# A change to a kernel

A Trainium2 kernel in raw Bass. Each change is traced through the code before it is run; then its result is given, and at the end why.

## The inputs

From the reference program:

~~~python
D_MODEL = 2048
BATCH = 1
SEQ = 512
DEPTH = 1
HEAD_DIM = 64
ATTN_GROUPS = ((128, 1), (512, 4), (2048, 16))
N_ATTN_GROUPS = len(ATTN_GROUPS)
ATTN_HEADS_PER_GROUP = 8
ATTN_HEADS = N_ATTN_GROUPS * ATTN_HEADS_PER_GROUP
ATTN_WIDTH = ATTN_HEADS * HEAD_DIM
ATTN_OUT_WIDTH = ATTN_HEADS_PER_GROUP * HEAD_DIM
ALIBI_MAX_BIAS = 8.0
RWKV_HEADS = 16
RWKV_WIDTH = RWKV_HEADS * HEAD_DIM
DECAY_LORA = 64
ICLR_LORA = 64
GATE_LORA = 160
N_DIRS = 2
N_BRANCHES = 2
RWKV_IN_WIDTH = 3 * RWKV_WIDTH + DECAY_LORA + ICLR_LORA + GATE_LORA
IN_WIDTH = 3 * ATTN_WIDTH + RWKV_IN_WIDTH + N_BRANCHES * D_MODEL
FFN_HIDDEN = -(-8 * D_MODEL // (3 * 256)) * 256
RMS_EPS = 1e-6
GN_EPS = 64e-5
L2_EPS = 1e-12
NEG_INF = -1e30
kernel_name = 'hybrid_dilated_attn_rwkv7_swiglu'
_drawn_inputs = setup_inputs
def setup_inputs(seed: int = 0) -> dict:
    key = jax.random.key(seed)
    ks = jax.random.split(key, 26)
    f32 = jnp.float32
    def nrm(k, shape, scale):
        return jax.random.normal(k, shape, f32) * scale
    L, C = DEPTH, RWKV_WIDTH
    ramp = jnp.linspace(-6.0, -1.0, C, dtype=f32)
    return {
        'x': nrm(ks[0], (BATCH, SEQ, D_MODEL), 1.0),
        'norm1_w': 1.0 + nrm(ks[1], (L, D_MODEL), 0.05),
        'w_in': nrm(ks[2], (L, D_MODEL, IN_WIDTH), D_MODEL ** -0.5),
        'b_gate': nrm(ks[3], (L, N_BRANCHES, D_MODEL), 0.1),
        'q_norm_w': 1.0 + nrm(ks[4], (L, HEAD_DIM), 0.05),
        'k_norm_w': 1.0 + nrm(ks[5], (L, HEAD_DIM), 0.05),
        'shift_mu_prev': jax.random.uniform(ks[6], (L, RWKV_IN_WIDTH), f32, 0.0, 0.5),
        'shift_mu_next': jax.random.uniform(ks[7], (L, RWKV_IN_WIDTH), f32, 0.0, 0.5),
        'decay_w0': ramp + nrm(ks[8], (L, N_DIRS, C), 0.1),
        'decay_w2': nrm(ks[9], (L, N_DIRS, DECAY_LORA, C), 0.5 * DECAY_LORA ** -0.5),
        'iclr_a0': nrm(ks[10], (L, N_DIRS, C), 0.1),
        'iclr_a2': nrm(ks[11], (L, N_DIRS, ICLR_LORA, C), 0.5 * ICLR_LORA ** -0.5),
        'gate_g2': nrm(ks[12], (L, GATE_LORA, C), GATE_LORA ** -0.5),
        'k_k': 0.85 + nrm(ks[13], (L, C), 0.05),
        'k_a': 1.0 + nrm(ks[14], (L, C), 0.05),
        'r_k': nrm(ks[15], (L, RWKV_HEADS, HEAD_DIM), 0.1),
        'ln_x_w': 1.0 + nrm(ks[16], (L, C), 0.05),
        'ln_x_b': nrm(ks[17], (L, C), 0.02),
        'w_branch_attn': nrm(ks[18], (L, ATTN_OUT_WIDTH, D_MODEL), ATTN_OUT_WIDTH ** -0.5),
        'w_branch_rwkv': nrm(ks[19], (L, C, D_MODEL), C ** -0.5),
        'w_out': nrm(ks[20], (L, D_MODEL, D_MODEL), D_MODEL ** -0.5),
        'norm2_w': 1.0 + nrm(ks[21], (L, D_MODEL), 0.05),
        'w_ffn_gate': nrm(ks[22], (L, D_MODEL, FFN_HIDDEN), D_MODEL ** -0.5),
        'w_ffn_up': nrm(ks[23], (L, D_MODEL, FFN_HIDDEN), D_MODEL ** -0.5),
        'w_ffn_down': nrm(ks[24], (L, FFN_HIDDEN, D_MODEL), FFN_HIDDEN ** -0.5),
    }
def setup_inputs(seed=0):
    import zlib
    import numpy as np
    out = dict(_drawn_inputs(seed))
    spreads = {}
    factors = {'b_gate': 4.112,
     'q_norm_w': 8.0,
     'k_norm_w': 8.0,
     'decay_w2': 4.689,
     'iclr_a0': 4.052,
     'k_k': 4.098,
     'k_a': 2.991,
     'ln_x_w': 3.573,
     'ln_x_b': 8.0}
    for name, (base, spread) in spreads.items():
        noise = np.random.default_rng([zlib.crc32(name.encode()), seed]).standard_normal(out[name].shape)
        drawn = base * np.exp(spread * noise) if base else spread * noise
        out[name] = __import__('jax').numpy.asarray(drawn.astype(out[name].dtype))
    for name, factor in factors.items():
        out[name] = (out[name] * factor).astype(out[name].dtype)
    return out
~~~

## The kernel

This version passes the check below. Parts that the changes do not touch are left out, as marked.

~~~python
from contextlib import ExitStack
import numpy as np
import concourse.bass as bass
from concourse import mybir
F32 = mybir.dt.float32
F32R = mybir.dt.float32r
ALU = mybir.AluOpType
ACT = mybir.ActivationFunctionType
AX = mybir.AxisListType
P = 128
SEQ, D_MODEL = 512, 2048
TT = SEQ // P
KD = D_MODEL // P
HEAD_DIM = 64
# ... lines 15 to 18 left out
RW = 1024
NPAIR = RW // P
# ... lines 21 to 30 left out
ROW_ATTN, ROW_RKV = 0, 3 * ATTN_WIDTH
ROW_SW = ROW_RKV + 3 * RW
ROW_IC = ROW_SW + 2 * RW
ROW_GATE = ROW_IC + 2 * RW
ROW_MIX = ROW_GATE + RW
ROW_KK = ROW_MIX + 2 * D_MODEL
ROW_BONUS = ROW_KK + RW
ROW_END = ROW_BONUS + RW
CH = 64
NCH = SEQ // CH
NQ = 4
HALF = 32
PARAMS = {}
# ... lines 44 to 51 left out
N_PARAM_A = PARAMS["w0"][0]
# ... lines 53 to 55 left out
def two_faced(nc, ctx, name, shape):
    with nc.sbuf_tensor(name + "_rounded", shape, F32R) as rounded:
        pass
    return rounded, ctx.enter_context(nc.sbuf_tensor(name + "_plain", shape, F32))
def weight_stream(nc, ctx, g, tag=""):
    g.w_raw = [ctx.enter_context(nc.sbuf_tensor(f"w_raw{s}{tag}", [P, KD, P], F32)) for s in range(2)]
    g.w_hi = [ctx.enter_context(nc.sbuf_tensor(f"w_hi{s}{tag}", [P, KD, P], F32R)) for s in range(2)]
    g.w_lo = [ctx.enter_context(nc.sbuf_tensor(f"w_lo{s}{tag}", [P, KD, P], F32R)) for s in range(2)]
    g.w_landed = [nc.alloc_semaphore(f"w_landed{s}{tag}") for s in range(2)]
    g.w_hi_ready = nc.alloc_semaphore(f"w_hi_ready{tag}")
    g.w_lo_ready = nc.alloc_semaphore(f"w_lo_ready{tag}")
    g.w_used = nc.alloc_semaphore(f"w_used{tag}")
# ... lines 68 to 72 left out
        self.slot, self.loads = c % 2, loads
    def count(self, back=0):
        return self.outer * self.outer_per + self.it * self.per + (self.c - back + 1)
    def slot_count(self, back=0):
        return (self.outer * (8 * self.outer_per) + self.it * (8 * self.per)
                + 16 * ((self.c - back) // 2 + 1 + self.loads))
def load_slab(sp, g, n, parts):
    if n.c >= 2:
        sp.wait_ge(g.w_lo_ready, n.count(2))
    at = 0
    for i, (k, view) in enumerate(parts):
        ins = sp.dma_start(g.w_raw[n.slot][:, at:at + k, :], view)
# ... lines 85 to 98 left out
    ins = None
# ... lines 100 to 103 left out
        ins = pe.matmul(bank, wh, hi[:, ka, :], start=False, stop=stop and j == len(ks) - 1)
    return ins
def param(g, name, i=0, n=1):
    at = PARAMS[name][0] + i
# ... lines 108 to 158 left out
def phase_setup(nc, g, a, xt):
    with ExitStack() as ctx:
        sb = lambda n, s, d=F32: ctx.enter_context(nc.sbuf_tensor(n, s, d))
# ... lines 162 to 179 left out
        zeroed, const_ready, ssq_ready, ms_ready = sem("zeroed"), sem("const_ready"), sem("ssq_ready"), sem("ms_ready")
# ... lines 181 to 186 left out
        def rows(name, src, n, lo_row=0):
            at = PARAMS[name][0] + lo_row
            t, at = (rows_a, at) if at < N_PARAM_A else (rows_b, at - N_PARAM_A)
# ... lines 190 to 193 left out
        for nm, key in (("mu_prev", "shift_mu_prev"), ("mu_next", "shift_mu_next")):
            rows(nm, a[key][:, 0:26 * P].rearrange("l (k p) -> (l k) p", p=P), 26)
            at = PARAMS[nm][0] + 26
            row_loads.append((rows_a[at:at + 1, 0:32], a[key][:, 26 * P:26 * P + 32]))
        for nm, key in (("qn", "q_norm_w"), ("kn", "k_norm_w")):
            at = PARAMS[nm][0]
# ... lines 200 to 320 left out
def phase_project(nc, g, a, zt):
# ... lines 322 to 328 left out
    with ExitStack() as ctx:
        sb = lambda n, s, d=F32: ctx.enter_context(nc.sbuf_tensor(n, s, d))
# ... lines 331 to 359 left out
        with nc.Block() as block:
# ... lines 361 to 402 left out
            def _(act):
# ... lines 404 to 437 left out
                for base, n, _, _, norms, w in SECTIONS:
                    last = base + n == SEND
# ... lines 440 to 493 left out
            def _(dve):
# ... lines 495 to 517 left out
                def norm(base, i, j, norms, w, first):
# ... lines 519 to 531 left out
                    dve.scalar_tensor_tensor(out=out[st.slot][:, :], in0=raw[st.slot][:, :], scalar=param(g, w),
                                             in1=y[:, :], op0=ALU.mult, op1=ALU.mult).then_inc(g.out_ready, 1)
                def turn(base, i, norms, w, first=False):
                    for j in range(UN):
                        st = Step(base + j, i, UN)
                        drain(st, first and j < 2)
                        if not w:
                            slot_free(st)
                            dve.wait_ge(drained, st.count() - C0)
                            dve.tensor_copy(out[st.slot][:, :], raw[st.slot][:, :]).then_inc(g.out_ready, 1)
                        elif j:
                            norm(base, i, j - 1, norms, w, first and j - 1 < 2)
# ... lines 544 to 547 left out
                for base, n, _, _, norms, w in SECTIONS:
                    skip = 1 if base == C0 else 0
                    if skip:
                        turn(base, 0, norms, w, first=True)
                    with dve.Fori(0, n // UN - skip) as i:
                        turn(base + skip * UN, i, norms + skip * UN, w)
NUNIT = 2 * 2 * NCH
AHEAD = 4
NSET = AHEAD + 1
DECAY_SCALE = float(np.exp(np.float64(-0.5)))
N_SLAB = 3 * NPAIR
EARLY_GATES = 5
NGATE = 32 - EARLY_GATES
KH = KD // 2
RAW_RING, HI_RING = 5, 4
# ... lines 563 to 578 stand in the diff
    if not 0 <= n < NUNIT:
        return False
    return name not in ("ts", "st", "state") or (n // 2) % NCH < NCH - 1
def slot_counts(stages):
    counts, c = {}, 0
    for slot in SLOTS:
        for name, which in stages:
            n = unit_at(slot, which)
# ... lines 587 to 590 left out
PE_AT, DVE_AT, ACT_AT = (slot_counts(s) for s in (PE_SLOT, DVE_SLOT, ACT_SLOT))
def phase_scan(nc, g, a, zt, yt, nb, yb):
    w_in = a["w_in"].rearrange("l (k p) n -> (l p) k n", p=P)
    with ExitStack() as ctx:
        sb = lambda n, s, d=F32: ctx.enter_context(nc.sbuf_tensor(n, s, d))
# ... lines 596 to 598 left out
        gbank = [ctx.enter_context(nc.psum_tensor(f"gbank{b}", [P, SEQ], F32)) for b in range(2)]
        r_in, k_in, kk_in, sw_in, ic_in, v_in = (sb(n, [P, NQ, CH]) for n in ("r_in", "k_in", "kk_in", "sw_in", "ic_in", "v_in"))
        cum, ex, e_inv, b0 = (sb(n, [P, NQ, CH]) for n in ("cum", "ex", "e_inv", "b0"))
        e_in, e_ex = sw_in, ex
        a_bd, b_bd, k_bd, v_bd, ak_bd = (sb(n, [P, NQ, P]) for n in ("a_bd", "b_bd", "k_bd", "v_bd", "ak_bd"))
# ... lines 604 to 615 left out
        w_lo, w_raw = two_faced(nc, ctx, "gate_w", [P, RAW_RING * KH, P])
        w_hi = sb("gate_w_hi", [P, HI_RING * KH, P], F32R)
        gate = [sb(f"gate{i}", [P, SEQ]) for i in range(2)]
        b_in, bonus = sb("b_in", [P, 5, HS]), sb("bonus", [P, HS])
        made, taken_dve, taken_act = sem("scan_made"), sem("scan_taken_dve"), sem("scan_taken_act")
        zeroed, prep_chain, prep_ready = sem("scan_zeroed"), sem("prep_chain"), sem("prep_ready")
        landed, n_stored, y_stored = sem("in_landed"), sem("n_stored"), sem("y_stored")
# ... lines 623 to 626 left out
        w_landed = [sem(f"gate_w_landed{i}") for i in range(RAW_RING)]
        hi_ready, lo_ready, w_used, gate_taken = sem("gate_hi_ready"), sem("gate_lo_ready"), sem("gate_w_used"), sem("gate_taken")
        gate_stored = [sem(f"gate_stored{i}") for i in range(2)]
        b_landed, b_chain, b_summed, b_ready, b_stored = (sem(n) for n in ("b_landed", "b_chain", "b_summed", "b_ready", "b_stored"))
        N_ZERO = 5 + 2 + 2 + 2
        def place(n):
            it, s = divmod(n, 2)
            h, i = divmod(it, NCH)
            return s, h, (i * CH if s == 0 else SEQ - CH - i * CH)
        def ordered(t, s):
# ... lines 637 to 642 stand in the diff
            return w_hi[:, (h % HI_RING) * KH:(h % HI_RING + 1) * KH, :]
        with nc.Block() as block:
            @block.gpsimd
            def _(pool):
                for t in (a_bd, b_bd, k_bd, v_bd, ak_bd, w_bd, u_bd, *d_bd):
                    pool.memset(t[:, :, :], 0.0).then_inc(zeroed, 1)
                for t in low:
                    pool.memset(t[:, :, :], 0.0).then_inc(zeroed, 1)
                for it in range(NUNIT // 2):
# ... lines 652 to 654 left out
                    done = it * 61
                    pool.memset(m[:, :, :].rearrange("p i t -> p (i t)")[:, 0:HALF * HALF:HALF + 1], 1.0).then_inc(inv_chain, 1)
                    done += 1
                    for j in range(HALF - 2, 0, -1):
# ... lines 659 to 663 left out
                        pool.wait_ge(inv_chain, done + 1)
                        pool.tensor_tensor(m[:, 0:j, j + 1:HALF], m[:, 0:j, j + 1:HALF], st, ALU.add).then_inc(inv_chain, 1)
                        done += 2
                        pool.wait_ge(inv_chain, done)
                    pool.engine_nop().then_inc(inverted, 1)
            @block.sync
            def _(sp):
                def load(n):
                    s, h, at = place(n)
                    rows = lambda base: zt[base + h * (NQ * P):base + (h + 1) * (NQ * P), at:at + CH].rearrange("(q p) c -> p q c", p=P)
                    for dst, base in ((sw_in, ROW_SW + s * RW), (kk_in, ROW_KK), (ic_in, ROW_IC + s * RW), (k_in, ROW_RKV + RW),
                                      (r_in, ROW_RKV), (v_in, ROW_RKV + 2 * RW)):
                        sp.dma_start(dst[:, :, :], rows(base)).then_inc(landed, 16)
                def weights(h):
                    if h >= RAW_RING:
                        sp.wait_ge(w_used, h - RAW_RING + 1)
# ... lines 680 to 685 stand in the diff
                load(0)
                for h in range(1, 4):
# ... lines 688 to 696 stand in the diff
                        sp.dma_start(nb[it % 4, s].rearrange("q p t -> p q t"), n_sb[:, :, :]).then_inc(n_stored, 16)
                        if s == 1:
                            sp.wait_ge(n_stored, 16 * (v + 1))
                            if it >= 2:
                                sp.wait_ge(inv_stored[it % 2], 16 * (it // 2))
                            for z in S2:
                                src = nb[it % 4, z].rearrange("q (e i) t -> (q e) i t", e=2)
                                for hb in range(2):
# ... lines 705 to 721 stand in the diff
                        sp.dma_start(yb[it % 2], blocks[it % 2][:, :, :].rearrange("p i t -> p (i t)")).then_inc(inv_stored[it % 2], 16)
                        sp.wait_ge(inv_stored[it % 2], 16 * (it // 2 + 1))
                        for s in S2:
                            n = 2 * it + s
                            if n >= 2:
                                sp.wait_ge(made, PE_AT["x3", n - 2])
                            else:
                                sp.wait_ge(zeroed, N_ZERO)
                            for hb in range(2):
                                src = yb[it % 2, 8 * (2 * hb + s):8 * (2 * hb + s) + 8, :].rearrange("(q e) (i t) -> e i q t", e=2, t=HALF)
                                for e in range(2):
                                    at = CH * e + HALF * hb
                                    sp.dma_start(d_bd[s][at:at + HALF, :, at:at + HALF], src[e]).then_inc(d_landed[s], 16)
                            for e in range(2):
# ... lines 736 to 751 stand in the diff
                    sp.wait_ge(gate_stored[i], 16 * ((NGATE - i + 1) // 2))
            @block.scalar
            def _(act):
                def compact(dst, src, sem_taken):
                    act.copy(dst[0:CH, :, :], src[0:CH, :, 0:CH])
                    act.copy(dst[CH:P, :, :], src[CH:P, :, CH:P]).then_inc(sem_taken, 1)
                def spread(dst, src, sem_taken):
# ... lines 759 to 782 stand in the diff
                        if name == "x1":
                            act.wait_ge(made, PE_AT["x1", n])
                            act.copy(x1[:, :, :], bank[0][:, :, :]).then_inc(taken_act, 1)
                        elif name == "ta":
                            act.wait_ge(made, PE_AT["ta", n])
                            compact(xar[st][:, :, CH:P], bank[4], taken_act)
                        elif name == "tb":
                            act.wait_ge(made, PE_AT["tb", n])
                            compact(rb[st][:, :, CH:P], bank[5], taken_act)
                        elif name == "wx":
                            act.wait_ge(made, PE_AT["x3", n])
# ... lines 794 to 796 left out
                        elif name == "tk":
                            act.wait_ge(made, PE_AT["tk", n])
                            compact(rk[st][:, :, CH:P], bank[1], taken_act)
                        elif name == "tv":
                            act.wait_ge(made, PE_AT["tv", n])
                            act.copy(v_t[st][:, :, :], bank[4][:, :, :]).then_inc(taken_act, 1)
                        elif name == "exps":
                            act.wait_ge(taken_dve, DVE_AT["decays", n])
                            act.activation(g_end[n % (NSET + 1)][:, :], by_scan(cum, s)[:, :, CH - 1], ACT.Exp, scale=-DECAY_SCALE)
# ... lines 806 to 811 stand in the diff
                        elif name == "y":
                            act.wait_ge(made, PE_AT["yh", n])
                            if n >= 1:
                                act.wait_ge(y_stored, 16 * n)
# ... lines 816 to 822 stand in the diff
                strict = g.order[:, 0:1, :].broadcast_to([P, NQ, CH])
# ... lines 824 to 831 stand in the diff
                    ins = dve.tensor_tensor(raw_half(w_lo, h)[:, r, :], raw_half(w_raw, h)[:, r, :], hi_half(h)[:, r, :].bitcast(F32), ALU.subtract)
                    if q == 1:
                        ins.then_inc(lo_ready, 1)
                def bonus_terms(b):
                    def par(name):
                        return param(g, name, b // 2)
                    dve.wait_ge(b_landed, 80 * (b + 1))
                    dve.tensor_tensor(b_in[:, 3, :], b_in[:, 3, :], b_in[:, 4, :], ALU.add).then_inc(b_chain, 1)
                    dve.wait_ge(b_chain, 4 * b + 1)
                    dve.tensor_scalar(b_in[:, 3, :], b_in[:, 3, :], -2.0, par("k_a"), ALU.add, ALU.mult).then_inc(b_chain, 1)
                    dve.wait_ge(b_chain, 4 * b + 2)
                    dve.scalar_tensor_tensor(out=b_in[:, 3, :], in0=b_in[:, 3, :], scalar=2.0, in1=b_in[:, 1, :],
                                             op0=ALU.add, op1=ALU.mult).then_inc(b_chain, 1)
                    dve.wait_ge(b_chain, 4 * b + 3)
                    dve.scalar_tensor_tensor(out=b_in[:, 0, :], in0=b_in[:, 0, :], scalar=par("r_k"), in1=b_in[:, 3, :],
                                             op0=ALU.mult, op1=ALU.mult).then_inc(b_chain, 1)
                def bonus_out(b):
# ... lines 849 to 867 stand in the diff
                        h = n // (2 * NCH)
                        if name == "ab":
                            dve.wait_ge(made, PE_AT["ab", n])
# ... lines 871 to 874 left out
                        elif name == "xadd":
                            dve.wait_ge(made, PE_AT["lx", n])
                            dve.tensor_tensor(xar[st][:, :, 0:P], xar[st][:, :, 0:P], bank[2][:, :, :], ALU.add).then_inc(taken_dve, 1)
                        elif name == "ak":
                            dve.wait_ge(made, PE_AT["ak", n])
                            for e in range(2):
                                r = slice(CH * e, CH * e + CH)
                                dve.tensor_tensor(ak_bd[r, :, r], bank[3][r, :, 0:CH], strict[r], ALU.mult)
                            dve.tensor_tensor(rk[st][:, :, 0:CH], bank[3][:, :, CH:P], within, ALU.mult).then_inc(taken_dve, 1)
                        elif name == "decays":
                            links = 4 * n
                            dve.wait_ge(landed, 96 * (n + 1))
# ... lines 887 to 898 left out
                        elif name == "qg":
                            dve.wait_ge(made, PE_AT["qg", n])
                            dve.tensor_tensor(qg[:, :, 0:CH], xar[st][:, :, P:3 * CH], bank[2][:, :, 0:CH], ALU.add)
                            dve.tensor_tensor(qg[:, :, CH:P], eyes, bank[2][:, :, CH:P], ALU.add).then_inc(taken_dve, 1)
                        elif name == "operands":
                            dve.wait_ge(taken_act, ACT_AT["exps", n])
                            dve.wait_ge(prep_chain, 4 * n + 4)
                            if n >= 1:
                                dve.wait_ge(made, PE_AT["tv", n - 1])
# ... lines 908 to 910 left out
                            dve.scalar_tensor_tensor(out=t[:, :, CH:P], in0=ordered(kk_in, s), scalar=-1.0, in1=by_scan(e_ex, s),
                                                     op0=ALU.mult, op1=ALU.mult).then_inc(prep_ready, 1)
                            dve.tensor_tensor(t[:, :, P:3 * CH], ordered(r_in, s), by_scan(e_in, s), ALU.mult)
                            for e in range(2):
# ... lines 915 to 921 stand in the diff
                                ins = dve.tensor_copy(a_bd[r, :, r], t[r, :, CH:P])
                            ins.then_inc(taken_dve, 1)
                        elif name == "state":
# ... lines 925 to 945 stand in the diff
                    pe.matmul(o, wl, g.h_hi[:, k, :], start=k == 0, stop=False)
                    pe.matmul(o, wh, g.h_lo[:, k, :], start=False, stop=False)
                    ins = pe.matmul(o, wh, g.h_hi[:, k, :], start=False, stop=k == KD - 1)
                    if kk == KH - 1:
                        ins.then_inc(w_used, 1)
                def stage(name, n, s, st):
                    if name == "x1":
                        pe.wait_ge(d_landed[s], 96 * (n // 2 + 1))
                        pe.wait_ge(taken_act, ACT_AT["akv", n])
                        if n >= 1:
                            pe.wait_ge(taken_act, ACT_AT["st" if has_stage("st", n - 1) else "y", n - 1])
                        for q in Q:
                            ins = pe.matmul(bank[0][:, q, :], d_bd[s][:, q, :], xar[st][:, q, 0:P], start=True, stop=True)
                    elif name == "ab":
                        pe.wait_ge(taken_dve, DVE_AT["operands", n])
                        if n >= 1:
                            pe.wait_ge(taken_act, ACT_AT["tk", n - 1])
                        for q in Q:
                            ins = pe.matmul(bank[1][:, q, :], b_bd[:, q, :], xar[st][:, q, CH:3 * CH], start=True, stop=True)
                    elif name == "lx":
                        pe.wait_ge(taken_act, ACT_AT["x1", n])
# ... lines 967 to 970 left out
                    elif name == "ak":
                        if n >= 1:
                            pe.wait_ge(taken_act, ACT_AT["akv", n - 1])
# ... lines 974 to 979 left out
                    elif name == "ta":
                        if n >= 1:
                            pe.wait_ge(taken_act, ACT_AT["tv", n - 1])
                        for q in Q:
                            ins = pe.transpose(bank[4][:, q, :], a_bd[:, q, :], g.ident[:, :])
                    elif name == "tb":
                        before = [x for x in (n - AHEAD - 1, n - AHEAD - 2) if has_stage("state", x)]
                        if n >= 1:
                            pe.wait_ge(taken_act, ACT_AT["tb", n - 1])
# ... lines 989 to 992 left out
                    elif name == "qg":
                        pe.wait_ge(taken_act, ACT_AT["wx", n])
                        for q in Q:
                            ins = pe.matmul(bank[2][:, q, :], w_bd[:, q, :], rb[st][:, q, :], start=True, stop=True)
                    elif name == "tk":
                        pe.wait_ge(taken_dve, DVE_AT["ab", n])
# ... lines 999 to 1005 stand in the diff
                        first = (n // 2) % NCH == 0
                        pe.wait_ge(taken_act, ACT_AT["ux", n])
                        pe.wait_ge(taken_dve, DVE_AT["qg", n])
                        if not first:
                            pe.wait_ge(taken_dve, DVE_AT["state", n - 2])
                        for q in Q:
                            o = bank[0][:, q, :]
                            pe.matmul(o, v_t[st][:, q, :], rk[st][:, q, :], start=True, stop=False)
                            ins = pe.matmul(o, u_bd[:, q, :], rb[st][:, q, :], start=False, stop=first)
                            if not first:
                                ins = pe.matmul(o, state[s][:, q, :], qg[:, q, :], start=False, stop=True)
                    elif name == "akv":
                        pe.wait_ge(taken_dve, DVE_AT["ak", n])
                        pe.wait_ge(taken_act, ACT_AT["tv", n])
                        for q in Q:
                            ins = pe.matmul(bank[3][:, q, :], ak_bd[:, q, :], v_t[st][:, q, :], start=True, stop=True)
                    elif name == "ts":
                        pe.wait_ge(taken_act, ACT_AT["st", n])
                        if has_stage("tb", n + AHEAD):
                            pe.wait_ge(taken_act, ACT_AT["tb", n + AHEAD])
                        elif n >= 1 and has_stage("state", n - 1):
                            pe.wait_ge(taken_dve, DVE_AT["state", n - 1])
# ... lines 1028 to 1048 stand in the diff
    eng_wait(dve.tensor_tensor(t, t, s, ALU.mult))
    eng_wait(dve.tensor_scalar(t, t, -0.5, 1.5, ALU.mult, ALU.add))
def windows(t):
# ... lines 1052 to 1054 left out
ATT_PER_PAIR = 6
N_ATT = (ATTN_HPG // 2) * ATT_PER_PAIR
N_SLOT = N_SLAB + EARLY_GATES
RING = 5
N_BC = 12
def att_unit(n):
    j, u = divmod(n, ATT_PER_PAIR)
# ... lines 1062 to 1064 left out
def att_pe(s):
    first = [("open", s, 4 if s == 0 else 0)]
    if is_key(s - 2):
        first.append(("heads", s - 2, 0))
    if s < N_ATT:
        first.append(("scores", s, 3))
    if 0 <= s - 1 < N_ATT:
        if (s - 1) % ATT_PER_PAIR == 0:
            j = (s - 1) // ATT_PER_PAIR
            first += [("turn_v0", j, 2), ("turn_v12", j, 2)]
        first += [("turn_p", s - 1, 5), ("sum", s - 1, 0)]
    if s == N_SLAB + 1:
        first += [("turn_rows", gr, 2) for gr in range(3)]
    if s == N_SLAB + 3:
        first += [("spread", n, 2) for n in range(8)]
# ... lines 1080 to 1126 left out
        for st in stages(s):
# ... lines 1128 to 1131 left out
def phase_attention(nc, g, a, zt, oat):
    w_in = a["w_in"].rearrange("l (k p) n -> (l p) k n", p=P)
    NP = ATTN_HPG // 2
    H = ATTN_HPG
    NH = 2 * N_SLOT
    with ExitStack() as ctx:
        sb = lambda n, s, d=F32: ctx.enter_context(nc.sbuf_tensor(n, s, d))
# ... lines 1139 to 1148 left out
        w_lo, w_raw = two_faced(nc, ctx, "slab_w", [P, RING * KH, P])
# ... lines 1150 to 1159 left out
        m_row, d_row, m_top, total = spare[0:3], spare[3:6], spare[6], spare[7]
# ... lines 1161 to 1165 left out
        made, taken_dve, taken_act, chain = sem("att_made"), sem("att_taken_dve"), sem("att_taken_act"), sem("att_chain")
        qk_landed = [sem(f"qk_landed{i}") for i in range(3)]
        v_landed = sem("v_landed")
        w_landed = [sem(f"slab_w_landed{i}") for i in range(RING)]
        hi_ready, lo_ready, w_used = sem("slab_hi_ready"), sem("slab_lo_ready"), sem("slab_w_used")
# ... lines 1171 to 1176 left out
        def raw_half(t, h):
            return t[:, (h % RING) * KH:(h % RING + 1) * KH, :]
        def hi_half(h):
            return w_hi[:, (h % (RING - 1)) * KH:(h % (RING - 1) + 1) * KH, :]
# ... lines 1181 to 1187 left out
        with nc.Block() as block:
            @block.sync
            def _(sp):
                def weights(h):
                    if h >= NH:
                        return
                    if h >= RING:
                        sp.wait_ge(w_used, h - RING + 1)
                    col, k = slab_rows(h // 2)[0], (h % 2) * KH
                    sp.dma_start(raw_half(w_raw, h), w_in[:, k:k + KH, col:col + P]).then_inc(w_landed[h % RING], 16)
                def load(dst, base, gr, j, signal):
                    row = ROW_ATTN + base + gr * H * HEAD_DIM + j * P
# ... lines 1200 to 1214 left out
                for s in range(N_SLOT + 2):
                    weights(2 * s + 4)
                    j, at = divmod(s, ATT_PER_PAIR)
# ... lines 1218 to 1231 left out
                    if 0 <= s - 1 < N_SLOT:
                        x, row = s - 1, slab_rows(s - 1)[1]
                        sp.wait_ge(taken_dve, freed(x))
                        sp.dma_start(zt[row:row + P, :], out[x % 2][:, :]).then_inc(out_stored[x % 2], 16)
                    if is_key(s - 2):
                        row = ROW_KK + ((s - 2) // 3) * P
# ... lines 1238 to 1252 left out
            def _(act):
                def high(h):
                    if h < NH:
                        act.wait_ge(w_landed[h % RING], 16 * (h // RING + 1))
                        if h >= RING - 1:
                            act.wait_ge(w_used, h - RING + 2)
                        act.copy(hi_half(h), raw_half(w_raw, h)).then_inc(hi_ready, 1)
# ... lines 1260 to 1498 left out
def phase_output(nc, g, a, zt, yt, xt, oat, out):
# ... lines 1500 to 1510 left out
    with ExitStack() as ctx:
# ... lines 1512 to 1519 left out
        NP = NPAIR
        wkv, y_back, bonus, gate = (g.act_plain[:, k * NP:(k + 1) * NP, :] for k in range(4))
# ... lines 1522 to 1963 left out
def build(nc, a, out):
    g = Shared()
    with ExitStack() as ctx:
        zt = nc.dram_tensor("zt", [ROW_END, SEQ], F32, kind="Internal").ap()
# ... lines 1968 to 1971 left out
        sb = lambda n, s, d=F32: ctx.enter_context(nc.sbuf_tensor(n, s, d))
        g.ident = sb("ident", [P, P])
        g.head_ones = sb("head_ones", [P, P])
# ... lines 1975 to 2023 left out
~~~

## The check

Each version is built for the chip and then run in the instruction-level simulator with its race detector on. The run must end, and the outputs must be finite and agree with the reference within bounds. A version can fail by a data race, a semaphore race, a deadlock, NaN or inf, wrong values, a read of memory that it has not written, or a refusal by the build. The simulator fills memory that was never written with NaN and refuses most reads of bytes that still belong to an earlier tile.

## Change 1, to the kernel above

~~~diff
--- before.py
+++ after.py
@@ -563,16 +563,38 @@
 HS = SEQ // 2
 PE_SLOT = (("x1", "u"), ("ab", "v"), ("lx", "u"), ("ak", "v"), ("x3", "u"), ("ta", "v"), ("tb", "v"), ("qg", "u"),
            ("tk", "v"), ("tv", "v"), ("yh", "u"), ("akv", "v"), ("ts", "u"))
-GATE_TILES = {"ab": 2, "ak": 2, "tb": 3, "tv": 2, "akv": 3, "ts": 4}
+GATE_SHARE = {"ab": 2, "ak": 2, "tb": 3, "tv": 2, "akv": 3, "ts": 4}
 DVE_SLOT = (("ab", "v"), ("xadd", "u"), ("ak", "v"), ("decays", "w"), ("qg", "u"), ("operands", "w"), ("state", "u"))
 ACT_SLOT = (("x1", "u"), ("ta", "v"), ("tb", "v"), ("wx", "u"), ("ux", "u"), ("tk", "v"), ("tv", "v"),
-            ("exps", "w"), ("akv", "v"), ("y", "u"), ("st", "u"))
+            ("exps", "w"), ("vbd", "w"), ("akv", "v"), ("y", "u"), ("st", "u"))
 SLOTS = range(-AHEAD - 1, NUNIT)
-def slab_in(slot):
-    return slot + AHEAD + 1
-def bonus_in(g, back):
-    b, even = divmod(g - back - 1, 2)
-    return b if not even and 0 <= b < 2 * NPAIR else None
+def tiles_before(slot):
+    first, last, total = AHEAD + 1, NUNIT - AHEAD, KD * NGATE
+    k = slot + first
+    if k <= first:
+        return KD * max(k, 0)
+    ends = 13 * AHEAD
+    if slot <= last:
+        return KD * first + (total - KD * first - ends) * slot // last
+    return min(total - ends + 13 * (slot - last), total)
+def tiles_after(slot, name):
+    names = list(GATE_SHARE)
+    share = sum(GATE_SHARE[x] for x in names[:names.index(name) + 1])
+    return tiles_before(slot) + (tiles_before(slot + 1) - tiles_before(slot)) * share // KD
+def next_halves(slot):
+    return [h for h in range(2 * NGATE) if tiles_before(slot + 1) <= KH * h < tiles_before(slot + 2)]
+def slab_end(slot):
+    c, done = divmod(tiles_before(slot), KD)
+    return c, KD - done
+SOON = 6
+def slab_done(slot):
+    c, left = slab_end(slot)
+    if c >= NGATE or left > tiles_before(slot + 1) - tiles_before(slot):
+        return None, False
+    return c, left < SOON
+def bonus_in(slot):
+    b, odd = divmod(slot + AHEAD - 1, 2)
+    return b if not odd and 0 <= b < 2 * NPAIR else None
 def unit_at(slot, which):
     return slot + {"u": 0, "v": AHEAD, "w": AHEAD + 1}[which]
 def has_stage(name, n):
@@ -637,6 +659,11 @@
             return t[:, :, ::-1] if s else t[:, :, :]
         def by_scan(t, s):
             return t[:, ::-1, :] if s else t[:, :, :]
+        def bonus_slot(b):
+            return 2 * b - AHEAD + 1
+        def bonus_bank(slot):
+            c, left = slab_end(slot)
+            return gbank[c % 2 if left < SOON else (c + 1) % 2]
         def raw_half(t, h):
             return t[:, (h % RAW_RING) * KH:(h % RAW_RING + 1) * KH, :]
         def hi_half(h):
@@ -680,6 +707,11 @@
                     c, k = h // 2, (h % 2) * KH
                     sp.dma_start(raw_half(w_raw, h), w_in[:, k:k + KH, COL_GATES + (c + EARLY_GATES) * P:COL_GATES + (c + EARLY_GATES + 1) * P]
                                  ).then_inc(w_landed[h % RAW_RING], 16)
+                def store_gate(c):
+                    if c is not None:
+                        row = ROW_MIX + (c + EARLY_GATES) * P
+                        sp.wait_ge(gate_taken, c + 1)
+                        sp.dma_start(zt[row:row + P, :], gate[c % 2][:, :]).then_inc(gate_stored[c % 2], 16)
                 def bonus_rows(b, row):
                     return zt[row + (b // 2) * P:row + (b // 2 + 1) * P, (b % 2) * HS:(b % 2 + 1) * HS]
                 weights(0)
@@ -688,9 +720,8 @@
                     weights(h)
                 for slot in SLOTS:
                     u, v, w = (unit_at(slot, x) for x in "uvw")
-                    c = slab_in(slot)
-                    if 2 * c + 4 < 2 * NGATE:
-                        weights(2 * c + 4)
+                    for h in next_halves(slot + 1)[:1]:
+                        weights(h)
                     if 0 <= v < NUNIT:
                         it, s = divmod(v, 2)
                         sp.wait_ge(taken_dve, DVE_AT["ab", v])
@@ -705,17 +736,15 @@
                                     at = 8 * (2 * hb + z)
                                     sp.dma_start(blocks[it % 2][at:at + 8, :, :],
                                                  src[:, hb * HALF:(hb + 1) * HALF, hb * HALF:(hb + 1) * HALF]).then_inc(n_landed[it % 2], 16)
-                    b = bonus_in(c, 2)
+                    b = bonus_in(slot - 1)
                     if b is not None:
                         sp.wait_ge(b_ready, b + 1)
                         sp.dma_start(bonus_rows(b, ROW_BONUS), bonus[:, :]).then_inc(b_stored, 16)
-                    b = bonus_in(c, 0)
+                    b = bonus_in(slot + 1)
                     if b is not None:
                         for i, row in enumerate((ROW_RKV, ROW_RKV + RW, ROW_RKV + 2 * RW, ROW_IC, ROW_IC + RW)):
                             sp.dma_start(b_in[:, i, :], bonus_rows(b, row)).then_inc(b_landed, 16)
-                    if 1 <= c <= NGATE:
-                        sp.wait_ge(gate_taken, c)
-                        sp.dma_start(zt[ROW_MIX + (c + EARLY_GATES - 1) * P:ROW_MIX + (c + EARLY_GATES) * P, :], gate[(c - 1) % 2][:, :]).then_inc(gate_stored[(c - 1) % 2], 16)
+                    store_gate(slab_done(slot - 1)[0])
                     if slot % 2 and 0 <= slot + 1 < NUNIT:
                         it = (slot + 1) // 2
                         sp.wait_ge(inverted, it + 1)
@@ -736,16 +765,18 @@
                                 at = CH * e
                                 sp.dma_start(low[s][at:at + HALF, :, at + HALF:at + CH],
                                              nb[it % 4, s, :, at:at + HALF, HALF:CH].rearrange("q i t -> i q t")).then_inc(d_landed[s], 16)
-                    if 2 * c + 5 < 2 * NGATE:
-                        weights(2 * c + 5)
+                    for h in next_halves(slot + 1)[1:]:
+                        weights(h)
                     if 0 <= w < NUNIT - 1:
                         sp.wait_ge(taken_dve, DVE_AT["operands", w])
+                        sp.wait_ge(taken_act, ACT_AT["vbd", w])
                         load(w + 1)
                     if 0 <= u < NUNIT:
                         s, h, at = place(u)
                         sp.wait_ge(taken_act, ACT_AT["y", u])
                         sp.dma_start(yt[s, h * NQ * P:(h + 1) * NQ * P, at:at + CH].rearrange("(q p) c -> p q c", p=P),
                                      y_sb[:, :, :]).then_inc(y_stored, 16)
+                store_gate(slab_done(NUNIT - 1)[0])
                 sp.wait_ge(y_stored, 16 * NUNIT)
                 sp.wait_ge(b_stored, 16 * 2 * NPAIR)
                 for i in range(2):
@@ -759,24 +790,30 @@
                     act.copy(dst[0:CH, :, 0:CH], src[0:CH, :, :])
                     act.copy(dst[CH:P, :, CH:P], src[CH:P, :, :]).then_inc(sem_taken, 1)
                 def high(h):
-                    if h < 2 * NGATE:
-                        act.wait_ge(w_landed[h % RAW_RING], 16 * (h // RAW_RING + 1))
-                        if h >= HI_RING:
-                            act.wait_ge(w_used, h - HI_RING + 1)
-                        act.copy(hi_half(h), raw_half(w_raw, h)).then_inc(hi_ready, 1)
+                    act.wait_ge(w_landed[h % RAW_RING], 16 * (h // RAW_RING + 1))
+                    if h >= HI_RING:
+                        act.wait_ge(w_used, h - HI_RING + 1)
+                    act.copy(hi_half(h), raw_half(w_raw, h)).then_inc(hi_ready, 1)
+                def take_gate(c):
+                    act.wait_ge(w_used, 2 * c + 2)
+                    if c >= 2:
+                        act.wait_ge(gate_stored[c % 2], 16 * (c // 2))
+                    act.copy(gate[c % 2][:, :], gbank[c % 2][:, :]).then_inc(gate_taken, 1)
+                act.wait_ge(zeroed, N_ZERO)
                 for h in range(3):
                     high(h)
                 for slot in SLOTS:
-                    c = slab_in(slot)
-                    if 1 <= c <= NGATE:
-                        act.wait_ge(w_used, 2 * c)
-                        if c >= 3:
-                            act.wait_ge(gate_stored[(c - 1) % 2], 16 * ((c - 1) // 2))
-                        act.copy(gate[(c - 1) % 2][:, :], gbank[(c - 1) % 2][:, :]).then_inc(gate_taken, 1)
+                    c, soon = slab_done(slot - 1)
+                    if c is not None and not soon:
+                        take_gate(c)
+                    c, soon = slab_done(slot)
                     for name, which in ACT_SLOT:
                         n = unit_at(slot, which)
                         if name == "tk":
-                            high(2 * c + 3)
+                            for h in next_halves(slot)[1:]:
+                                high(h)
+                        if name == "exps" and soon:
+                            take_gate(c)
                         if not has_stage(name, n):
                             continue
                         s, st = n % 2, n % NSET
@@ -806,6 +843,14 @@
                             act.activation(e_in[:, :, :], cum[:, :, :], ACT.Exp, scale=-DECAY_SCALE)
                             act.activation(e_ex[:, :, :], ex[:, :, :], ACT.Exp, scale=-DECAY_SCALE)
                             act.activation(e_inv[:, :, :], cum[:, :, :], ACT.Exp, scale=DECAY_SCALE).then_inc(taken_act, 1)
+                        elif name == "vbd":
+                            act.wait_ge(landed, 96 * (n + 1))
+                            if n >= 1:
+                                act.wait_ge(made, PE_AT["tv", n - 1])
+                            for e in range(2):
+                                r = slice(CH * e, CH * e + CH)
+                                ins = act.copy(v_bd[r, :, r], ordered(v_in, s)[r])
+                            ins.then_inc(taken_act, 1)
                         elif name == "akv":
                             act.wait_ge(made, PE_AT["akv", n])
                             compact(xar[st][:, :, 0:CH], bank[3], taken_act)
@@ -816,7 +861,11 @@
                             act.copy(ordered(y_sb, s), bank[0][:, :, 0:CH]).then_inc(taken_act, 1)
                         elif name == "st":
                             spread(w_bd, bank[0][:, :, CH:P], taken_act)
-                    high(2 * c + 4)
+                    for h in next_halves(slot + 1)[:1]:
+                        high(h)
+                c, soon = slab_done(NUNIT - 1)
+                if c is not None and not soon:
+                    take_gate(c)
             @block.vector
             def _(dve):
                 dve.wait_ge(zeroed, N_ZERO)
@@ -824,8 +873,6 @@
                 within = g.order[:, 1:2, :].broadcast_to([P, NQ, CH])
                 eyes = g.eyes[:, :].unsqueeze(1).broadcast_to([P, NQ, CH])
                 def low_part(h, q):
-                    if h >= 2 * NGATE:
-                        return
                     if q == 0:
                         dve.wait_ge(hi_ready, h + 1)
                     r = slice(q * (KH // 2), (q + 1) * (KH // 2))
@@ -849,19 +896,25 @@
                     dve.wait_ge(b_summed, b + 1)
                     if b >= 1:
                         dve.wait_ge(b_stored, 16 * b)
-                    dve.tensor_tensor(bonus[:, :], b_in[:, 2, :], gbank[1][:, 0:HS], ALU.mult).then_inc(b_ready, 1)
+                    dve.tensor_tensor(bonus[:, :], b_in[:, 2, :], bonus_bank(bonus_slot(b))[:, 0:HS], ALU.mult).then_inc(b_ready, 1)
                 for h in range(2):
                     for q in range(2):
                         low_part(h, q)
                 for slot in SLOTS:
-                    c = slab_in(slot)
-                    low_part(2 * c + 2, 0)
+                    first, second = next_halves(slot)[:1], next_halves(slot)[1:]
+                    b = bonus_in(slot)
+                    for h in first:
+                        low_part(h, 0)
                     for name, which in DVE_SLOT:
                         n = unit_at(slot, which)
                         if name == "xadd":
-                            low_part(2 * c + 2, 1)
+                            for h in first:
+                                low_part(h, 1)
                         if name == "state":
-                            low_part(2 * c + 3, 0)
+                            for h in second:
+                                low_part(h, 0)
+                        if name == "decays" and b is not None and slab_end(slot)[1] >= SOON:
+                            bonus_out(b)
                         if not has_stage(name, n):
                             continue
                         s, st = n % 2, n % NSET
@@ -915,7 +968,6 @@
                                 r = slice(CH * e, CH * e + CH)
                                 dve.tensor_tensor(b_bd[r, :, r], ordered(b0, s)[r], by_scan(e_inv, s)[r], ALU.mult)
                                 dve.tensor_tensor(k_bd[r, :, r], ordered(k_in, s)[r], by_scan(e_inv, s)[r], ALU.mult)
-                                dve.tensor_copy(v_bd[r, :, r], ordered(v_in, s)[r])
                             dve.wait_ge(prep_ready, n + 1)
                             for e in range(2):
                                 r = slice(CH * e, CH * e + CH)
@@ -925,21 +977,23 @@
                             dve.wait_ge(made, PE_AT["ts", n])
                             ge = g_end[n % (NSET + 1)][:, :].unsqueeze(2).broadcast_to([P, NQ, P])
                             dve.tensor_tensor(state[s][:, :, :], bank[5][:, :, :], ge, ALU.mult).then_inc(taken_dve, 1)
-                    low_part(2 * c + 3, 1)
-                    if bonus_in(c, 0) is not None:
-                        bonus_terms(bonus_in(c, 0))
-                    if bonus_in(c, 1) is not None:
-                        bonus_out(bonus_in(c, 1))
+                    for h in second:
+                        low_part(h, 1)
+                    if b is not None and slab_end(slot)[1] < SOON:
+                        bonus_out(b)
+                    if bonus_in(slot + 1) is not None:
+                        bonus_terms(bonus_in(slot + 1))
             @block.tensor
             def _(pe):
                 Q = range(NQ)
-                def gate_tile(c, k):
+                def gate_tile(i, bonuses):
+                    c, k = divmod(i, KD)
                     h, kk = 2 * c + k // KH, k % KH
                     if k == 0:
                         if c >= 2:
                             pe.wait_ge(gate_taken, c - 1)
-                            if c % 2:
-                                pe.wait_ge(b_ready, (c - 1) // 2)
+                        if bonuses[c % 2]:
+                            pe.wait_ge(b_ready, bonuses[c % 2])
                     if kk == 0:
                         pe.wait_ge(lo_ready, h + 1)
                     wh, wl, o = hi_half(h)[:, kk, :], raw_half(w_lo, h)[:, kk, :], gbank[c % 2][:, :]
@@ -999,7 +1053,7 @@
                         for q in Q:
                             ins = pe.transpose(bank[1][:, q, :], k_bd[:, q, :], g.ident[:, :])
                     elif name == "tv":
-                        pe.wait_ge(taken_act, ACT_AT["ta", n])
+                        pe.wait_ge(taken_act, max(ACT_AT["ta", n], ACT_AT["vbd", n]))
                         for q in Q:
                             ins = pe.transpose(bank[4][:, q, :], v_bd[:, q, :], g.ident[:, :])
                     elif name == "yh":
@@ -1028,21 +1082,28 @@
                         for q in Q:
                             ins = pe.transpose(bank[5][:, q, :], w_bd[:, q, :], g.ident[:, :])
                     ins.then_inc(made, 1)
+                bonuses = [0, 0]
+                def sum_bonus(b, slot, taken):
+                    pe.wait_ge(b_chain, 4 * b + 4)
+                    pe.wait_ge(gate_taken, min(taken, NGATE))
+                    pe.matmul(bonus_bank(slot)[:, 0:HS], g.head_ones[:, :], b_in[:, 0, :], start=True, stop=True).then_inc(b_summed, 1)
                 for slot in SLOTS:
-                    c, k = slab_in(slot), 0
+                    at, b = tiles_before(slot), bonus_in(slot)
+                    c, left = slab_end(slot)
                     for name, which in PE_SLOT:
                         n = unit_at(slot, which)
                         if has_stage(name, n):
                             stage(name, n, n % 2, n % NSET)
-                        if c < NGATE:
-                            for k in range(k, k + GATE_TILES.get(name, 0)):
-                                gate_tile(c, k)
-                            k += 1 if name in GATE_TILES else 0
-                        b = bonus_in(c, 1)
-                        if name == "akv" and b is not None:
-                            pe.wait_ge(b_chain, 4 * b + 4)
-                            pe.wait_ge(gate_taken, min(c, NGATE))
-                            pe.matmul(gbank[1][:, 0:HS], g.head_ones[:, :], b_in[:, 0, :], start=True, stop=True).then_inc(b_summed, 1)
+                        if name == "akv" and b is not None and left < SOON:
+                            sum_bonus(b, slot, c + 1)
+                            bonuses[c % 2] = b + 1
+                        if name in GATE_SHARE:
+                            for at in range(at, tiles_after(slot, name)):
+                                gate_tile(at, bonuses)
+                            at = tiles_after(slot, name)
+                        if name == "ab" and b is not None and left >= SOON:
+                            sum_bonus(b, slot, c)
+                            bonuses[(c + 1) % 2] = b + 1
 def rsqrt_newton(eng_wait, dve, y, t, s):
     eng_wait(dve.reciprocal(y, y))
     eng_wait(dve.tensor_tensor(t, y, y, ALU.mult))
~~~

### Trace

1. The diff, hunk by hunk.
   - Tables: `GATE_TILES` becomes `GATE_SHARE`, `ACT_SLOT` gains `vbd`, and helpers spread 432 gate tiles over slots -5..31.
   - `bonus_slot`, `bonus_bank`: the bonus sum may use either `gbank`.
   - SP: `store_gate`, `weights` by `next_halves`, shifted `bonus_in`, a `vbd` wait before `load(w + 1)`, and a last store.
   - ACT: `high` without its guard, `take_gate`, a `zeroed` wait, `vbd` writing `v_bd`, and a last take.
   - DVE: `low_part` by `next_halves`, `bonus_out` at `decays` or at slot end, and the `v_bd` copy removed.
   - PE: `gate_tile(i, bonuses)`, the `tv` wait, and `sum_bonus` after `ab` or before the `akv` tiles.

2. `tiles_before`. Slots -5..0 give 0, 16, 32, 48, 64, 80. Then 80 + 300*slot//28 gives slot 1: 90, slot 2: 101, slot 3: 112, slot 27: 369, slot 28: 380. After that come 393, 406, 419, and 432 for slot 32. Steps are 16, then 10 or 11, then 13. All 27*16 = 432 tiles are issued, since the cumulative share at `ts` is 16/16. The share names stand in `PE_SLOT` order, so `at` only grows.

3. Is every half loaded, split and used once, in order? `next_halves(-5)` is [2, 3]. ACT starts with 0, 1, 2, takes 3 at `tk`, then 4 at slot end. DVE starts with 0, 1, then takes 2, 3. SP starts with 0..3, then 4, 5. Later, `next_halves(-1)` = [10, 11], `(0)` = [12], `(1)` = [13], `(2)` = [14, 15], `(27)` = [48, 49], `(28)` = [50], `(29)` = [51, 52], `(30)` = [53], `(31)` = []. No slot has three halves, so `[:1]` and `[1:]` cover everything. The removed guards are not needed, because `range(2 * NGATE)` bounds h.

4. Can the ring waits lock? `high(h)` needs `w_used >= h - 3`, tile 8(h-3). For h = 11 at `tk` of slot -1 that is tile 64, and the slot starts at 64. For h = 49 in slot 27 it is 368 against 369. For h = 52 in slot 29 it is 392 against 393. `weights(h)` needs tile 8(h-4). For 50 in slot 27 that is 368 against 369, and for 53 in slot 29 it is 392 against 393. `weights(52)`, second in slot 28, needs 384, four tiles into a slot starting at 380. PE gets there without that load, because halves up to 49 were prepared before. Each `w_landed` count still has one load in flight, since reuse of a raw slot waits on `w_used`.

5. `lo_ready`: a half starting in slot s+1 has its low part issued by DVE in slot s, from ACT highs at the end of s-1 and at `tk` of s. The dependence runs from earlier slots to later ones.

6. `slab_done`. Slot -6 has a step of 0 and left 16, so None. Slot -5 gives (0, not soon), taken at the start of slot -4. Slot 31 has c = 26, left = 13, step 13, so the slab is done and the last `take_gate` and `store_gate` serve it. No step exceeds 16, so at most one slab ends in a slot. The final waits, 16*14 and 16*13, match 14 even and 13 odd slabs.

7. The soon case, left <= 5. With step 10 the `tv` share gives 10*9//16 = 5 tiles, with 11 it gives 6, with 13 it gives 7. Slab c therefore ends by PE's `tv` tiles. ACT runs `take_gate(c)` at `exps`, before waiting for `decays`, with only PE work up to `tv` required. PE at `akv` waits for `gate_taken` c+1. ACT `akv` comes after that take, so the two do not wait on each other.

8. Could `take_gate` wait for ever on `gate_stored`? Slab c-2 ends 32 tiles earlier. For a take at the start of s+1, its last tile is at most tb(s)-17, in slot s-2 or earlier. SP then issues its store by slot s-1, after the matching `gate_taken`.

9. Bonus in PSUM, left >= 6. `bonus_bank` is `gbank[(c + 1) % 2]`, holding slab c-1. `sum_bonus(b, slot, c)` waits for `gate_taken` >= c, so ACT has read it. The `ab` tiles number at most 2, hence still slab c in the other bank. Slot 1 is the tightest: tb = 90, c = 5, left = 6, bank 0. Slab 6 starts at tile 96, in the `akv` share, and `gate_tile` waits for `b_ready` 3. DVE reaches `bonus_out(2)` at `decays`, needing only PE `ab`, `lx`, `ak` and the sum, all earlier.

10. Left < 6: the bonus goes to the bank of slab c, after ACT's take. Slab c+1 fills the other bank. Slab c+2 starts at least 17 tiles from the slot's start, so in slot s+1 at the earliest, and waits for `b_ready`; DVE signals it at the end of slot s. The start flag of the bonus clears bits only in a bank with no open gate group, so the accumulation rule in the Trainium skill's PSUM page is kept.

11. Two bonuses in one bank without a wait? `sum_bonus(b)` waits for `b_chain` 4b+4. `bonus_terms(b)` waits for `b_landed`, whose loads SP issues after `b_ready` for b-1. The older read of the bank is thus complete. The same chain protects `b_in`. `bonus` is covered by `b_stored, 16 * b`.

12. Bonus indices: `bonus_in` gives b = 0 at slot -3 and b = 15 at slot 27. `bonus_slot(b)` = 2b - 3 agrees. Loads and terms run one slot before, stores one after, the last in slot 28. `b_stored` reaches 256.

13. `v_bd`: who writes before the first read? Pool memsets total 5+2+2+2 = 11 = `N_ZERO`, which ACT now waits for. ACT `vbd` waits for `landed` 96(n+1) and for `tv` of n-1, the printed reader of `v_bd`. PE `tv` waits for the max of `ta` and `vbd`. `vbd` of n runs in slot n-5, `ta` in n-4, so both are covered. The increment sits on the second copy, and the ScalarE queue is strict FIFO. Counts in `ACT_AT` come from the table and gain exactly one per unit.

14. `v_in` reuse: SP waits for `operands` and `vbd` of w before `load(w + 1)`, so `landed` cannot mix two loads. The removed DVE copy carried no increment. Of PE work, `vbd` waits only on `tv` of its own slot, already awaited by ACT's `tv`. Half-partition ACT copies start at 0 and 64, the form `compact` uses, with SBUF operands ScalarE may read and write.

15. Names: in DVE `b` must survive the stages to slot end. The printed stages do not assign it; some stage lines are left out. `h` is reassigned before use in stages. PE's `stage` is a function and cannot disturb `at` or `c`. SBUF does not grow.

16. No fault stands. The riskiest access is the bonus matmul into a gate bank, closed by `gate_taken` before it and `if bonuses[c % 2]: pe.wait_ge(b_ready, ...)` after it. The forecast is a pass.

Verdict before the run: it passes the check (chance of passing: 89 in 100).

### Result

The version passed the check. It also gave the right result on a Trainium2 chip.

## Why change 1 passed

A near version deadlocked:

~~~text
DeadlockException: Deadlock detected!
simulate(): machine quiescent with 27 timeline(s) still parked — deadlock:
  core 0 I-11044: parked on SemWait { wait: SyncWait { sync_type: semaphore, id: 100, ant_name: Some("scan_made"), wait_mode: sem_ge_imm, wait_value: Some(54), wait_reg: None }, receive_overhead_ns: 7 }
  core 0 I-12855: parked on SemWait { wait: SyncWait { sync_type: semaphore, id: 131, ant_name: Some("b_ready"), wait_mode: sem_ge_imm, wait_value: Some(3), wait_reg: None }, receive_overhead_ns: 12 }
[cut]
~~~

From that version to this one:

~~~diff
--- before.py
+++ after.py
@@ -587,5 +587,5 @@
     c, done = divmod(tiles_before(slot), KD)
     return c, KD - done
-SOON = 7
+SOON = 6
 def slab_done(slot):
     c, left = slab_end(slot)
@@ -993,6 +993,6 @@
                         if c >= 2:
                             pe.wait_ge(gate_taken, c - 1)
-                        if bonuses:
-                            pe.wait_ge(b_ready, bonuses)
+                        if bonuses[c % 2]:
+                            pe.wait_ge(b_ready, bonuses[c % 2])
                     if kk == 0:
                         pe.wait_ge(lo_ready, h + 1)
@@ -1083,5 +1083,5 @@
                             ins = pe.transpose(bank[5][:, q, :], w_bd[:, q, :], g.ident[:, :])
                     ins.then_inc(made, 1)
-                bonuses = 0
+                bonuses = [0, 0]
                 def sum_bonus(b, slot, taken):
                     pe.wait_ge(b_chain, 4 * b + 4)
@@ -1097,5 +1097,5 @@
                         if name == "akv" and b is not None and left < SOON:
                             sum_bonus(b, slot, c + 1)
-                            bonuses = b + 1
+                            bonuses[c % 2] = b + 1
                         if name in GATE_SHARE:
                             for at in range(at, tiles_after(slot, name)):
@@ -1104,5 +1104,5 @@
                         if name == "ab" and b is not None and left >= SOON:
                             sum_bonus(b, slot, c)
-                            bonuses = b + 1
+                            bonuses[(c + 1) % 2] = b + 1
 def rsqrt_newton(eng_wait, dve, y, t, s):
     eng_wait(dve.reciprocal(y, y))
~~~

The tightest point is bonus 2 in slot 1: `tiles_before(1)` is 90, so c = 5 and left = 6. The near version had `SOON = 7`, so it summed this bonus at `akv` and set the single counter to 3. The `tv` share had ended slab 5 at tile 95, so the next `akv` tile, 96, opened slab 6 and waited for `b_ready` 3. The vector engine gives that only after its `state` stage, which waits for `PE_AT["ts", 1]`. By the tables this is 4*7 + 13 + 13 = 54, and PE issues `ts` after `akv`. The message names `scan_made` 54 and `b_ready` 3, likely these two engines.

Now `SOON = 6` puts this sum after `ab`, in `gbank[0]`. DVE runs `bonus_out(2)` at `decays`, so slab 6's wait is met without `ts`.

`SOON` alone would not suffice. In slot 7, left is 5 and the step 10, so bonus 5 goes late into `gbank[1]` and slab 10 opens in `gbank[0]` during the `akv` share. `if bonuses[c % 2]:` waits only for a bonus in the slab's own bank. A single counter would wait there for `b_ready` 6 and close the same cycle (not run). The rule comes from the code: a wait must not need a signal whose producer waits for later work of the waiting queue.

The trace in hindsight. The forecast was right. Step 9 decided it: it singled out slot 1 and placed `bonus_out(2)` at `decays`, before `ts`. Steps 7 and 10 closed the late case, with the slab done by `tv` and the next slab in the other bank. The trace did not run slot 7, where the per-bank list is what matters. Step 15 left one doubt, whether left-out DVE stage lines reassign `b`; the pass makes that unlikely.

To carry over. When work is spread unevenly over slots and shares two PSUM banks, compute for each bonus slot where the next slab opens. Check that its wait covers only its own bank and is signalled before the producer needs later PE work.
